# A change to a kernel

A Trainium2 kernel in Tile. Each change is traced through the code before it is run; then its result is given, and at the end why.

## The inputs

From the reference program:

~~~python
D_MODEL = 2048
BATCH = 1
SEQ = 256
DEPTH = 2
DEC_BATCH = 1
DEC_SEQ = 512
PAST_LEN = 128
N_BRANCH = 4
W_BR = D_MODEL // N_BRANCH
D_MIX = N_BRANCH * W_BR
H_GDN = 4
DK_GDN = W_BR // H_GDN
GDN_CONV = 5
GDN_CHUNK = 64
H_DIFF = 4
DV_DIFF = W_BR // H_DIFF
DQK_DIFF = DV_DIFF // 2
ROT_DIM = DQK_DIFF // 4
ROPE_THETA = 500000.0
Q_BLOCK = 128
CONV_W = 3
H_MEM = 4
D_MEM_HEAD = W_BR // H_MEM
N_MEM = 256
EPS = 1e-6
IN_SPLITS = (3 * W_BR, 2 * H_GDN, 2 * H_GDN, W_BR,
             W_BR, W_BR, W_BR, W_BR,
             W_BR, W_BR, W_BR, W_BR,
             W_BR, W_BR)
IN_COLS = sum(IN_SPLITS)
IN_SPLIT_IDX = tuple(int(i) for i in np.cumsum(IN_SPLITS)[:-1])
kernel_name = 'hybrid_gdn_diffattn_shortconv_memory_encoder'
_drawn_inputs = setup_inputs
def setup_inputs(seed: int = 0) -> dict:
    key = jax.random.key(seed)
    ks = jax.random.split(key, 20)
    nrm = jax.random.normal
    dt = jnp.exp(jax.random.uniform(ks[10], (DEPTH, 2, H_GDN), minval=math.log(1e-3), maxval=math.log(1e-1)))
    return {
        'x_prompt': nrm(ks[0], (BATCH, SEQ, D_MODEL), jnp.float32),
        'x_sample': nrm(ks[1], (DEC_BATCH, DEC_SEQ, D_MODEL), jnp.float32),
        'mem_prompt': nrm(ks[2], (BATCH, N_MEM, D_MODEL), jnp.float32),
        'mem_sample': nrm(ks[3], (DEC_BATCH, N_MEM, D_MODEL), jnp.float32),
        'norm_pre': 1.0 + 0.01 * nrm(ks[4], (DEPTH, D_MODEL), jnp.float32),
        'norm_post': 1.0 + 0.01 * nrm(ks[5], (DEPTH, D_MODEL), jnp.float32),
        'norm_mem': 1.0 + 0.01 * nrm(ks[6], (DEPTH, D_MODEL), jnp.float32),
        'w_in': nrm(ks[7], (DEPTH, D_MODEL, IN_COLS), jnp.float32) * D_MODEL ** -0.5,
        'gdn_conv': nrm(ks[8], (DEPTH, GDN_CONV, 3 * W_BR), jnp.float32) * GDN_CONV ** -0.5,
        'gdn_A_log': jnp.log(jax.random.uniform(ks[9], (DEPTH, 2, H_GDN), minval=1.0, maxval=16.0)),
        'gdn_dt_bias': jnp.log(jnp.expm1(dt)),
        'gdn_norm': 1.0 + 0.01 * nrm(ks[11], (DEPTH, DK_GDN), jnp.float32),
        'diff_lambda': 0.1 * nrm(ks[12], (DEPTH, 4, DQK_DIFF), jnp.float32),
        'diff_norm': 1.0 + 0.01 * nrm(ks[13], (DEPTH, DV_DIFF), jnp.float32),
        'conv_w': nrm(ks[14], (DEPTH, CONV_W, W_BR), jnp.float32) * CONV_W ** -0.5,
        'w_mem_kv': nrm(ks[15], (DEPTH, D_MODEL, 2 * W_BR), jnp.float32) * D_MODEL ** -0.5,
        'w_out': nrm(ks[16], (DEPTH, D_MIX, D_MODEL), jnp.float32) * D_MIX ** -0.5,
    }
def setup_inputs(seed=0):
    import zlib
    import numpy as np
    out = dict(_drawn_inputs(seed))
    spreads = {}
    factors = {'norm_pre': 2.798,
     'norm_post': 4.923,
     'norm_mem': 42.136,
     'gdn_norm': 189.685,
     'diff_norm': 200.0,
     'diff_lambda': 3.959}
    for name, (base, spread) in spreads.items():
        noise = np.random.default_rng([zlib.crc32(name.encode()), seed]).standard_normal(out[name].shape)
        drawn = base * np.exp(spread * noise) if base else spread * noise
        out[name] = __import__('jax').numpy.asarray(drawn.astype(out[name].dtype))
    for name, factor in factors.items():
        out[name] = (out[name] * factor).astype(out[name].dtype)
    return out
~~~

## The kernel

This version passes the check below. Parts that the changes do not touch are left out, as marked.

~~~python
import math
from contextlib import ExitStack
import numpy as np
import concourse.bass as bass
import concourse.tile as tile
from concourse import mybir
F32 = mybir.dt.float32
F32R = mybir.dt.float32r
I32 = mybir.dt.int32
AF = mybir.ActivationFunctionType
ALU = mybir.AluOpType
AX = mybir.AxisListType
PSUM = bass.MemoryType.PSUM
DRAM = bass.MemoryType.DRAM
P = 128
D = 2048
KT = D // P
NS, NP = 512, 256
T = NS + NP
NCH = T // P
DEPTH = 2
NMEM = 256
EPS = 1e-6
GROUPS = ((0, NS, 0, 4), (NS, NP, 4, 2))
COL = dict(aq=0, ak=512, av=1024, az=1552, bq=2064, bk=2576, bv=3088, bz=3600,
           cb=4112, cc=4624, cx=5136, cz=5648, mq=6160, mz=6672)
DECO, BETO = 1536, 1544
PARTS = dict(A=("ak", "aq", "av", "az"), B=("bq", "bk", "bv", "bz"), C=("cc", "cx", "cb", "cz"), M=("mq", "mz"))
def unit_order():
    u = [(p, h) for h in range(3) for g in "ABCM" for p in PARTS[g]]
    return u + [(p, 3) for p in PARTS["A"] + PARTS["B"] + ("cc", "cx", "mq", "mz", "cb", "cz")]
UNITS = unit_order()
UIDX = {u: i for i, u in enumerate(UNITS)}
NU = len(UNITS)
YORD = [0, 4, 8, 12, 1, 5, 9, 13, 2, 6, 10, 14, 3, 7, 15, 11]
NSLOT = 24
TICK = 0.6
class Job:
    def __init__(self, src, segs, out, done=None, ready=None, wscale=None, start=None):
        self.src, self.segs, self.out, self.done, self.ready = src, segs, out, done, ready
        self.wscale, self.start = wscale, start
        self.w = [None] * 4
class Task:
    def __init__(self, gen):
        self.gen, self.need, self.wait = gen, 0, 0
class Trunk:
    def __init__(self, ctx, tc, io):
        self.ctx, self.tc, self.nc, self.io = ctx, tc, tc.nc, io
        self.uid = 0
        self.cst = ctx.enter_context(tc.tile_pool(name="cst", bufs=1))
        self.hp = ctx.enter_context(tc.tile_pool(name="hp", bufs=KT))
        self.wp = ctx.enter_context(tc.tile_pool(name="wp", bufs=3))
        self.sm = ctx.enter_context(tc.tile_pool(name="sm", bufs=2))
        self.pp = ctx.enter_context(tc.tile_pool(name="pp", bufs=2, space=PSUM))
        self.ps = ctx.enter_context(tc.tile_pool(name="ps", bufs=4, space=PSUM))
        self.dr = ctx.enter_context(tc.tile_pool(name="dr", bufs=2, space=DRAM))
        self.tasks = []
        self.jobs = []
    def nm(self, s):
        self.uid += 1
        return f"{s}_{self.uid}"
    def small(self, m, tag, bufs=None):
        return self.sm.tile([P, m], F32, tag=tag, name=self.nm(tag), bufs=bufs)
    def psl(self):
        return self.ps.tile([P, 512], F32, tag="s", name=self.nm("s"))
    def ppt(self):
        return self.pp.tile([P, 1024], F32, tag="pp", name=self.nm("pp"))
    def sc(self, name="t"):
        return self.wk.tile([P, 774], F32, tag="t", name=self.nm(name), bufs=NSLOT)
    def sc3(self, name="t"):
        return self.sc(name)[:, :T].rearrange("p (n c) -> p n c", n=NCH)
    def hslot(self, g):
        return self.hp.tile([P, 2, GROUPS[g][1]], F32R, tag=f"h{g}", name=self.nm(f"h{g}"))
    def spawn(self, gen, front=False):
        t = Task(gen)
        if front:
            self.tasks.insert(0, t)
        else:
            self.tasks.append(t)
    def tick(self):
        room = 4
        for t in list(self.tasks):
            if t.wait > 0:
                t.wait -= 1
                continue
            if t.need > room:
                continue
            room -= t.need
            try:
                r = next(t.gen)
            except StopIteration:
                self.tasks.remove(t)
                continue
            t.need, t.wait = r if isinstance(r, tuple) else (r or 0, 0)
    def until(self, cond):
        n = 0
        while not cond():
            self.tick()
            n += 1
            assert n < 2000, "a task waits for something that never comes"
    def wload(self, i):
        if i < len(self.quarters):
            job, q = self.quarters[i]
            rf = self.wp.tile([P, 4, P], F32, tag="raw", name=self.nm("raw"))
            self.nc.sync.dma_start(rf, job.src[:, 4 * q:4 * q + 4, :])
            job.w[q] = rf
    def wsplit(self, i):
        if i >= len(self.quarters):
            return
        nc = self.nc
        job, q = self.quarters[i]
        rf = job.w[q]
        hi = self.wp.tile([P, 4, P], F32R, tag="hi", name=self.nm("hi"))
        lo = self.wp.tile([P, 4, P], F32R, tag="lo", name=self.nm("lo"))
        if job.wscale is None:
            nc.scalar.copy(hi, rf)
            nc.vector.tensor_tensor(lo, rf, hi.bitcast(F32), ALU.subtract)
        else:
            for j in range(4):
                w = job.wscale[:, 4 * q + j:4 * q + j + 1]
                nc.scalar.activation(hi[:, j, :], rf[:, j, :], AF.Copy, scale=w)
                nc.vector.scalar_tensor_tensor(lo[:, j, :], rf[:, j, :], w, hi[:, j, :].bitcast(F32),
                                               ALU.mult, ALU.subtract)
        job.w[q] = (hi, lo)
    def run_jobs(self):
        nc = self.nc
        self.quarters = [(job, q) for job in self.jobs for q in range(4)]
        for i in range(3):
            self.wload(i)
        for i in range(2):
            self.wsplit(i)
        work = 1.0
        for i, (job, q) in enumerate(self.quarters):
            if q == 0 and job.start is not None:
                job.start()
            if work >= TICK or q == 0:
                self.tick()
                work = 0.0
            work += sum(GROUPS[g][1] for g in job.segs) / T
            self.wload(i + 3)
            self.wsplit(i + 2)
            if job.ready is not None:
                self.until(lambda: job.ready(q))
            if q == 0:
                job.ps = job.out()
            hi, lo = job.w[q]
            for j in range(4):
                k = 4 * q + j
                for w, x in ((hi, 0), (hi, 1), (lo, 0)):
                    for g in job.segs:
                        o, n = GROUPS[g][:2]
                        nc.tensor.matmul(job.ps[:, o:o + n], w[:, j, :], job.H[g][k][:, x, :],
                                         start=(k == 0 and w is hi and x == 0), stop=(k == KT - 1 and w is lo))
            if q == 3 and job.done is not None:
                job.done(job.ps)
        self.until(lambda: not self.tasks)
    def job(self, src, segs, out, H, **kw):
        j = Job(src, segs, out, **kw)
        j.H = H
        self.jobs.append(j)
        return j
    def load_consts(self):
        nc, io, cst = self.nc, self.io, self.cst
        def ld(name, shape, src):
            t = cst.tile(shape, F32, name=name)
            nc.gpsimd.dma_start(t, src)
            return t
        self.nmem = cst.tile([P, DEPTH, KT], F32, name="nmem_s")
        nc.scalar.dma_start(self.nmem, io["nmem"])
        m = ld("masks_s", [P, 6, P], io["masks"])
        self.ident, self.LE, self.GT, self.GE, self.LT, self.ones = (m[:, i, :] for i in range(6))
        self.npre = ld("npre_s", [P, DEPTH, KT], io["npre"])
        self.npost = ld("npost_s", [P, DEPTH, KT], io["npost"])
        self.ropeC = ld("ropeC", [P, NS], io["rope_c"])
        self.ropeS = ld("ropeS", [P, NS], io["rope_s"])
        self.gconv = ld("gconv_s", [P, DEPTH, 12, 5], io["gconv"])
        self.cconv = ld("cconv_s", [P, DEPTH, 4, 3], io["cconv"])
        self.gn = ld("gnorm_s", [P, DEPTH], io["gnorm"])
        self.dn = ld("dnorm_s", [P, DEPTH], io["dnorm"])
        self.dtb = ld("dtb_s", [P, DEPTH, 8], io["dtb"].partition_broadcast(P))
        self.alog = ld("alog_s", [P, DEPTH, 8], io["alog"].partition_broadcast(P))
    def params(self):
        nc, cst = self.nc, self.cst
        lpt, prt = self.sc("lp"), self.sc("lpr")
        lp = lpt[:, 0:512].rearrange("p (l a c) -> p l a c", l=DEPTH, a=4)
        pr = prt[:, 0:256].rearrange("p (l a c) -> p l a c", l=DEPTH, a=2)
        nc.gpsimd.dma_start(lp, self.io["dlam"].partition_broadcast(P))
        self.gnw = cst.tile([P, DEPTH], F32, name="gnw")
        nc.vector.tensor_scalar(self.gnw, self.gn, 0.5, None, ALU.mult)
        self.dnw = cst.tile([P, DEPTH], F32, name="dnw")
        self.nA = cst.tile([P, DEPTH, 8], F32, name="nA")
        nc.scalar.activation(self.nA, self.alog, AF.Exp)
        nc.vector.tensor_scalar(self.nA, self.nA, -1.0, None, ALU.mult)
        self.nlam = cst.tile([P, DEPTH], F32, name="nlam")
        sm = cst.tile([P, DEPTH, 2], F32, name="lamsm")
        for l in range(DEPTH):
            li = 0.8 - 0.6 * math.exp(-0.3 * l)
            nc.vector.tensor_scalar(self.dnw[:, l:l + 1], self.dn[:, l:l + 1], 0.5 * (1.0 - li), None, ALU.mult)
            for j in range(2):
                nc.vector.tensor_tensor(pr[:, l, j, :], lp[:, l, 2 * j, :], lp[:, l, 2 * j + 1, :], ALU.mult)
        nc.vector.tensor_reduce(sm, pr, AX.X, ALU.add)
        nc.scalar.activation(sm, sm, AF.Exp)
        for l in range(DEPTH):
            li = 0.8 - 0.6 * math.exp(-0.3 * l)
            nc.vector.tensor_tensor(self.nlam[:, l:l + 1], sm[:, l, 1:2], sm[:, l, 0:1], ALU.subtract)
            nc.vector.tensor_scalar(self.nlam[:, l:l + 1], self.nlam[:, l:l + 1], -li, None, ALU.add)
    def rsqrt(self, s, m, tag="rs"):
        nc = self.nc
        y = self.small(m, tag + "y")
        t = self.small(m, tag + "t")
        nc.vector.tensor_scalar(y.bitcast(I32), s.bitcast(I32), 1, None, ALU.logical_shift_right)
        nc.vector.tensor_scalar(y.bitcast(I32), y.bitcast(I32), -1, 0x5F3759DF, ALU.mult, ALU.add)
        for _ in range(3):
            nc.vector.tensor_tensor(t, y, y, ALU.mult)
            nc.vector.scalar_tensor_tensor(t, t, -0.5, s, ALU.mult, ALU.mult)
            nc.vector.scalar_tensor_tensor(y, t, 1.5, y, ALU.add, ALU.mult)
        return y
    def rstd_rows(self, acc, off, width, out):
        nc = self.nc
        nch = width // P
        yield 1
        ps = self.psl()
        for n in range(nch):
            nc.tensor.matmul(ps[:, n:n + 1], acc[:, off + n * P:off + (n + 1) * P], self.ones[:, 0:1])
        s = self.small(nch, "nbs")
        nc.vector.tensor_scalar(s, ps[:, :nch], 1.0 / D, EPS, ALU.mult, ALU.add)
        y = self.rsqrt(s, nch, "nb")
        dgt = self.sc("dg")
        dg = dgt[:, :width].rearrange("p (n c) -> p n c", n=nch)
        nc.vector.tensor_tensor(dg, self.ident.unsqueeze(1).to_broadcast([P, nch, P]),
                                y.unsqueeze(2).to_broadcast([P, nch, P]), ALU.mult)
        yield 2
        for o in range(0, width, 512):
            w = min(512, width - o)
            pb = self.psl()
            nc.tensor.matmul(pb[:, :w], self.ones, dgt[:, o:o + w])
            nc.scalar.copy(out[:, off + o:off + o + w], pb[:, :w])
    def split(self, slot, t):
        nc = self.nc
        nc.scalar.copy(slot[:, 0, :], t)
        nc.vector.tensor_tensor(slot[:, 1, :], t, slot[:, 0, :].bitcast(F32), ALU.subtract)
    def memory_jobs(self):
        nc, io = self.nc, self.io
        W = 2 * NMEM
        self.kTd = [self.dr.tile([P, 4, W], F32, tag=f"kTd{l}", name=f"kTd{l}", bufs=1) for l in range(DEPTH)]
        self.vd = [self.dr.tile([P, 4, 512], F32, tag=f"vd{l}", name=f"vd{l}", bufs=1) for l in range(DEPTH)]
        H = [[], None]
        self.mem_rb, self.kv_done = None, 0
        def load():
            acc = self.sc("macc")
            mt = []
            for k in range(KT):
                t = self.sc("mem")[:, :W]
                nc.sync.dma_start(t, io["memT"][k * P:(k + 1) * P, :])
                mt.append(t)
            for q in range(4):
                for k in range(4 * q, 4 * q + 4):
                    s = self.hslot(0)
                    H[0].append(s)
                    if k % 2:
                        nc.vector.tensor_copy(s[:, 0, :], mt[k])
                        nc.gpsimd.tensor_tensor(s[:, 1, :], mt[k], s[:, 0, :].bitcast(F32), ALU.subtract)
                    else:
                        self.split(s, mt[k])
                yield 0
            for k in range(KT):
                if k == 0:
                    nc.scalar.activation(acc[:, :W], mt[k], AF.Square)
                elif k % 2:
                    sq = self.sc("msq")[:, :W]
                    nc.gpsimd.tensor_tensor(sq, mt[k], mt[k], ALU.mult)
                    nc.vector.tensor_tensor(acc[:, :W], acc[:, :W], sq, ALU.add)
                else:
                    sq = self.sc("msq")[:, :W]
                    nc.scalar.activation(sq, mt[k], AF.Square)
                    nc.gpsimd.tensor_tensor(acc[:, :W], acc[:, :W], sq, ALU.add)
                if k % 8 == 7:
                    yield 0
            rb = self.sc("mrb")
            yield from self.rstd_rows(acc, 0, W, rb)
            self.mem_rb = rb
            yield 0
            self.params()
        def evac(l, c):
            def done(ps):
                def go():
# ... lines 287 to 291 left out
                    if c < 4:
                        yield 0
                        nc.sync.dma_start(self.kTd[l][:, c, :], t[:, :W])
                        return
                    yield 1
# ... lines 297 to 301 left out
                    yield 0
                    nc.sync.dma_start(self.vd[l][:, :, (c - 4) * P:(c - 3) * P],
                                      t2[:, :W].rearrange("p (m c) -> p m c", m=4))
                self.spawn(go(), front=True)
            return done
        self.spawn(load())
        for l in range(DEPTH):
            for c in range(8):
                last = l == DEPTH - 1 and c == 7
                self.job(io["wkv"][l, c], (0,), self.ppt, H, done=evac(l, c), wscale=self.nmem[:, l, :],
                         ready=lambda q, i=8 * l + c: len(H[0]) >= 4 * q + 4 and self.kv_done >= i - 1,
                         start=(lambda: self.spawn(self.first_sample())) if last else
                               ((lambda: self.spawn(self.first_x())) if l == 0 and c == 2 else None))
    def first_x(self):
        nc, io = self.nc, self.io
        acc = self.sc("xacc")
        xs = self.xs = []
        self.x_rb = None
        for k in range(KT):
            t = self.sc("x")[:, :T]
            nc.sync.dma_start(t, io["xT"][k * P:(k + 1) * P, :])
            xs.append(t)
            if k % 2:
                yield 0
        for k in range(KT):
            if k == 0:
                nc.scalar.activation(acc[:, :T], xs[k], AF.Square)
            else:
                sq = self.sc("xsq")[:, :T]
                nc.scalar.activation(sq, xs[k], AF.Square)
                nc.gpsimd.tensor_tensor(acc[:, :T], acc[:, :T], sq, ALU.add)
            yield 0
        rb = self.sc("xrb")
        yield from self.rstd_rows(acc, 0, T, rb)
        yield 0
        for k in range(KT):
            nc.vector.scalar_tensor_tensor(xs[k], xs[k], self.npre[:, 0, k:k + 1], rb[:, :T], ALU.mult, ALU.mult)
            s = self.hslot(1)
            self.split(s, xs[k][:, NS:T])
            self.Hl[0][1].append(s)
            yield 0
        self.x_rb = rb
    def first_sample(self):
        for q in range(4):
            yield 0
            while self.x_rb is None:
                yield 0
            for k in range(4 * q, 4 * q + 4):
                s = self.hslot(0)
                self.split(s, self.xs[k][:, 0:NS])
                self.Hl[0][0].append(s)
    def decay_weights(self, l):
        nc = self.nc
        rawt = self.sc("dbraw")
        raw = rawt[:, 0:KT * 16].rearrange("p (k c) -> p k c", k=KT)
        nc.sync.dma_start(raw, self.io["wdb"][l])
        yield 0
        wt = self.wk.tile([P, 774], F32R, tag="t", name=self.nm("dbw"), bufs=NSLOT)
        w = self.dbw = wt[:, 0:KT * 32].rearrange("p (k c) -> p k c", k=KT)
        nc.scalar.copy(w[:, :, 0:16], raw)
        nc.vector.tensor_tensor(w[:, :, 16:32], raw, w[:, :, 0:16].bitcast(F32), ALU.subtract)
    def decay_products(self, l, g, H):
        nc, w = self.nc, self.dbw
        o, n = GROUPS[g][:2]
        ps = self.psl()
        for k in range(KT):
            for x in range(2):
                nc.tensor.matmul(ps[:32, :n], w[:, k, :], H[g][k][:, x, :],
                                 start=(k == 0 and x == 0), stop=(k == KT - 1 and x == 1))
        if self.dT is None:
            self.dT = self.sc("dT")
        nc.scalar.copy(self.dT[:32, o:o + n], ps[:32, :n])
# ... lines 374 to 393 left out
        be = self.small(8 * NCH, "be4", 2).rearrange("p (e n) -> p e n", e=8)
# ... lines 395 to 414 left out
    def gate(self, ps):
        nc = self.nc
        g = self.sc("gate")
        nc.scalar.activation(g[:, :T], ps[:, :T], AF.Tanh, scale=0.5)
        nc.vector.scalar_tensor_tensor(g[:, :T], g[:, :T], 1.0, ps[:, :T], ALU.add, ALU.mult)
        return g
    def head_norm_out(self, o, c, w, st, l, yi):
# ... lines 422 to 427 left out
        yield 0
        if c is not None:
            c2 = self.small(NCH, "c2")
            nc.vector.tensor_tensor(c2, c, c, ALU.mult)
            nc.vector.tensor_tensor(so, so, c2, ALU.mult)
        nc.vector.tensor_scalar(so, so, 1.0 / P, EPS, ALU.mult, ALU.add)
        r = self.rsqrt(so, NCH, "hn")
        if c is not None:
            nc.vector.tensor_tensor(r, r, c, ALU.mult)
        nc.gpsimd.tensor_tensor(o, o, r.unsqueeze(2).to_broadcast([P, NCH, P]), ALU.mult)
        while "g" not in st:
            yield 0
        g = st["g"]
# ... lines 441 to 443 left out
        for off, ln, n0, nn in GROUPS:
# ... lines 445 to 448 left out
        for (off, ln, n0, nn), pt in zip(GROUPS, pts):
            nc.vector.scalar_tensor_tensor(y[:, off:off + ln], pt[:, :ln], w, g[:, off:off + ln], ALU.mult, ALU.mult)
        yield from self.store_y(l, yi, y)
    def store_y(self, l, yi, y):
        yield 0
        self.nc.sync.dma_start(self.yd[yi], y[:, :T])
        self.ydone.add((l, yi))
    def gdn_conv(self, l, ti, ps, dst, st, flag):
# ... lines 457 to 461 left out
        nc.scalar.copy(cb[:, 516:772], ps[:, 512:768])
        acc = self.sc("cva")
        a = acc[:, 0:770]
        w = self.gconv[:, l, ti, :]
        nc.vector.tensor_scalar(a, cb[:, 0:770], w[:, 0:1], None, ALU.mult)
# ... lines 467 to 471 left out
        for (off, ln, n0, nn), s in zip(GROUPS, (0, 514)):
            nc.vector.scalar_tensor_tensor(
                dst[:, n0:n0 + nn, :], cb[:, s:s + ln].rearrange("p (n c) -> p n c", n=nn), 1.0,
                acc[:, s:s + ln].rearrange("p (n c) -> p n c", n=nn), ALU.add, ALU.mult)
        st[flag] = dst
    def A(self, l, h):
        st = {}
        def conv(flag, ti):
            return lambda ps: self.spawn(self.gdn_conv(l, ti, ps, self.sc3("a" + flag), st, flag), front=True)
        def gate(ps):
            def go():
                st["g"] = self.gate(ps)
                yield 0
            self.spawn(go(), front=True)
        return dict(ak=(lambda: self.spawn(self.gdn(l, h, st)), conv("k", 4 + h)), aq=(None, conv("q", h)),
                    av=(None, conv("v", 8 + h)), az=(None, gate))
    def gdn(self, l, h, st):
        nc = self.nc
        while l not in self.dec:
            yield 0
        dec = self.dec[l]
# ... lines 493 to 499 left out
        A = []
        for d in range(2):
# ... lines 502 to 511 left out
            A.append(a)
        while "k" not in st:
            yield 0
        k = st["k"]
# ... lines 516 to 519 left out
        for off, ln, n0, nn in GROUPS:
# ... lines 521 to 535 left out
        U = []
        for d in range(2):
            nc.vector.tensor_tensor(nD[:, d, :], dec["be"][:, 2 * h + d, :], rk2, ALU.mult)
# ... lines 539 to 543 left out
        yield 0
        while "q" not in st:
            yield 0
        q = st["q"]
# ... lines 548 to 563 left out
        for off, ln, n0, nn in GROUPS:
# ... lines 565 to 573 left out
        nc.vector.tensor_scalar(cq, rq, P ** -0.5, None, ALU.mult)
        while "v" not in st:
            yield 0
        v = st["v"]
        yield 2
        nv = self.sc3("nv")
        for off, ln, n0, nn in GROUPS:
# ... lines 581 to 583 left out
            nc.vector.tensor_tensor(nv[:, n0:n0 + nn, :], pt[:, :ln].rearrange("p (n c) -> p n c", n=nn),
                                    nE[:, n0:n0 + nn].unsqueeze(2).to_broadcast([P, nn, P]), ALU.mult)
        while "inv" not in st:
            yield 0
        o = self.sc3("ao")
        yield from self.gdn_scan(h, dec, k, q, ktok, nv, U, A, nD, nDR, o)
        yield from self.head_norm_out(o, cq, self.gnw[:, l:l + 1], st, l, h)
    def gdn_inverse(self, wt, st):
        nc, wk = self.nc, self.wk
# ... lines 593 to 600 left out
        ud = self.dr.tile([2, NCH, P, 32], F32, tag="ud", name=self.nm("ud"))
        nc.sync.dma_start(ud.rearrange("d n p c -> p d n c"), cd)
        yield 0
        ul = wk.tile([48, 32, 32], F32, tag="ul", name=self.nm("ul"), bufs=1)
        nc.sync.dma_start(ul, ud.rearrange("d n (b r) c -> (d n b) r c", b=4))
        tl = self.sc("tl")[:48]
        yield 0
# ... lines 608 to 619 left out
        xd = self.dr.tile([2, NCH, P, 32], F32, tag="xd", name=self.nm("xd"))
        nc.sync.dma_start(xd.rearrange("d n (b r) c -> (d n b) r c", b=4), ul)
        yield 0
        c2t = self.sc("c2")
        c2 = c2t[:, :2 * NCH * 32].rearrange("p (d n c) -> p d n c", d=2, n=NCH)
        nc.sync.dma_start(c2, xd.rearrange("d n p c -> p d n c"))
        yield 0
        ct = self.sc("ct")
# ... lines 628 to 644 left out
        for n in range(NCH):
            for d, R, C in pairs:
                rhs = c2[b32[R], 0, n, :] if d == 0 else ct[b32[R], n, :]
                nc.tensor.matmul(z3[b32[C], n, :], wt[d][b32[R], n, b32[C]], rhs)
        zt = self.sc("z")
# ... lines 650 to 669 left out
        for n in range(NCH):
            for d in range(2):
                R, C = h64[d], h64[1 - d]
# ... lines 673 to 679 left out
        for n in range(NCH):
            for d in range(2):
                R, C = h64[d], h64[1 - d]
                nc.tensor.matmul(w3[R, n, :], z[C, n, :], wt[d][C, n, C])
        for d in range(2):
            R, C = h64[d], h64[1 - d]
            nc.vector.tensor_copy(wt[d][R, :, C], w3[R])
        st["inv"] = True
    def gdn_scan(self, h, dec, k, q, ktok, nv, W, A, nD, nDR, o):
        nc, wk = self.nc, self.wk
        chains = [(0, [0, 1, 2, 3]), (1, [3, 2, 1, 0]), (0, [4, 5]), (1, [5, 4])]
        S = [None] * 4
        seen = set()
        def add_o(n, src, sc=None):
            if n not in seen:
                if sc is None:
                    nc.vector.tensor_copy(o[:, n, :], src)
                else:
                    nc.vector.tensor_scalar(o[:, n, :], src, sc, None, ALU.mult)
                seen.add(n)
            elif sc is None:
                nc.vector.tensor_tensor(o[:, n, :], o[:, n, :], src, ALU.add)
            else:
                nc.vector.scalar_tensor_tensor(o[:, n, :], src, sc, o[:, n, :], ALU.mult, ALU.add)
        def quad(name):
            return self.sc(name)[:, 0:512].rearrange("p (a c) -> p a c", a=4)
        for step in range(4):
            act = [(ci, d, ch[step], step == len(ch) - 1) for ci, (d, ch) in enumerate(chains) if step < len(ch)]
            r = {}
            if step == 0:
                for ci, d, n, _ in act:
                    r[ci] = nv[:, n, :]
            else:
                yield 2
                rt = quad("r")
# ... lines 715 to 730 left out
            for ci, d, n, _ in act:
                nc.tensor.matmul(pb[:, ci * P:(ci + 1) * P], W[d][:, n, :], r[ci])
            for ci, d, n, last in act:
                nc.scalar.activation(xt[:, ci, :], pb[:, ci * P:(ci + 1) * P], AF.Copy, scale=nD[:, d, n:n + 1])
                if not last:
                    nc.vector.tensor_scalar(xrt[:, ci, :], pb[:, ci * P:(ci + 1) * P], nDR[:, d, n:n + 1], None, ALU.mult)
            yield 2
            pc = {}
            for i in range(0, len(act), 2):
                pt = self.psl()
                for j, (ci, d, n, last) in enumerate(act[i:i + 2]):
                    pc[ci] = pt[:, j * 256:(j + 1) * 256]
                    if not last:
                        nc.tensor.matmul(pc[ci][:, P:2 * P], ktok[:, n, :], xrt[:, ci, :])
                    nc.tensor.matmul(pc[ci][:, 0:P], A[d][:, n, :], xt[:, ci, :])
            for ci, d, n, last in act:
                if last:
                    continue
                src = pc[ci][:, P:2 * P]
                if step == 0:
                    S[ci] = wk.tile([P, P], F32, tag=f"S{ci}", name=self.nm("S"), bufs=1)
                    nc.vector.tensor_copy(S[ci], src)
                else:
                    nc.vector.scalar_tensor_tensor(S[ci], S[ci], dec["eT"][:, 2 * h + d, n:n + 1], src,
                                                   ALU.mult, ALU.add)
# ... lines 756 to 762 left out
        for off, ln, _, _ in GROUPS:
            nc.gpsimd.tensor_tensor(t[:, off:off + ln], t[:, off:off + ln], self.ropeC[:, :ln], ALU.mult)
        yield 0
        for off, ln, _, _ in GROUPS:
# ... lines 767 to 772 left out
        st = {}
        def qk(flag, scale):
            def done(ps):
                def go():
                    t = self.sc("b" + flag)
                    nc.scalar.activation(t[:, :T], ps[:, :T], AF.Copy, scale=scale)
                    yield 0
                    yield from self.rope(t[:, :T])
                    st[flag] = t
                self.spawn(go(), front=True)
            return done
        def vdone(ps):
            def go():
                vT = self.sc("vT")
                nc.scalar.copy(vT[:, :T], ps[:, :T])
                yield 2
                v = self.sc3("bv")
                for off, ln, n0, nn in GROUPS:
                    pt = self.psl()
                    for n in range(nn):
                        nc.tensor.transpose(pt[:, n * P:(n + 1) * P], vT[:, (n0 + n) * P:(n0 + n + 1) * P], self.ident)
                    nc.scalar.copy(v[:, n0:n0 + nn, :].rearrange("p n c -> p (n c)"), pt[:, :ln])
                st["v"] = v
            self.spawn(go(), front=True)
        def gate(ps):
            def go():
                st["g"] = self.gate(ps)
                yield 0
            self.spawn(go(), front=True)
        return dict(bq=(lambda: self.spawn(self.diff(l, h, st)), qk("q", 0.125)), bk=(None, qk("k", 1.0)),
                    bv=(None, vdone), bz=(None, gate))
    def diff(self, l, h, st):
        while "k" not in st or "q" not in st:
            yield 0
        o = self.sc3("bo")
        st["n"] = 0
        t = Task(self.diff_group(l, GROUPS[0], st, o))
        self.tasks.append(t)
        yield from self.diff_group(l, GROUPS[1], st, o)
        while st["n"] < 2:
            yield 0
        yield from self.head_norm_out(o, None, self.dnw[:, l:l + 1], st, l, 4 + h)
    def diff_group(self, l, group, st, o):
        nc = self.nc
        q, k = st["q"], st["k"]
        off, ln, n0, nn = group
        for qb in range(nn):
# ... lines 820 to 823 left out
            E = [self.sc("E")[:, :ln] for _ in range(2)]
# ... lines 825 to 840 left out
            PT = self.sc("PT")
            nc.scalar.copy(PT[:, :ln], pt[:, :ln])
            while "v" not in st:
                yield 0
            yield 1
# ... lines 846 to 852 left out
    def M(self, l, h):
        nc = self.nc
        st = {}
        def start():
            kv = [self.sc("mk")[:, :2 * NMEM], self.sc("mv")[:, :512].rearrange("p (m c) -> p m c", m=4)]
            nc.sync.dma_start(kv[0], self.kTd[l][:, h, :])
            nc.sync.dma_start(kv[1], self.vd[l][:, :, h * P:(h + 1) * P])
            st["kv"] = kv
        def qdone(ps):
            def go():
                q = self.sc("mq")
                nc.scalar.copy(q[:, :T], ps[:, :T])
                st["q"] = q
                yield 0
            self.spawn(go(), front=True)
            self.spawn(self.mem(l, h, st))
        def gate(ps):
            def go():
                st["g"] = self.gate(ps)
                yield 0
            self.spawn(go(), front=True)
        return dict(mq=(start, qdone), mz=(None, gate))
    def mem(self, l, h, st):
        nc = self.nc
        scale = P ** -0.5
        while "q" not in st:
            yield 0
        q, (kT, v) = st["q"], st["kv"]
        y = None
        for p in range(3):
            g = 0 if p < 2 else 1
            yield 1
            pt = self.psl()
# ... lines 886 to 907 left out
            PT = self.sc("mPT")
            nc.scalar.copy(PT[:, :512], pq)
            while "g" not in st:
                yield 0
            yield 1
# ... lines 913 to 920 left out
    def C(self, l, i):
        nc = self.nc
        st = {}
        def cc(ps):
            def go():
                st["c"] = self.sc("cc")
                nc.scalar.copy(st["c"][:, :T], ps[:, :T])
                yield 0
            self.spawn(go(), front=True)
        def cx(ps):
            def go():
# ... lines 932 to 936 left out
                yield 0
                acc = st["a"] = self.sc("ca")
                a = acc[:, 0:769]
                w = self.cconv[:, l, i, :]
                nc.vector.tensor_scalar(a, cb[:, 0:769], w[:, 0:1], None, ALU.mult)
                for t in (1, 2):
                    nc.vector.scalar_tensor_tensor(a, cb[:, t:t + 769], w[:, t:t + 1], a, ALU.mult, ALU.add)
            self.spawn(go(), front=True)
        def cbd(ps):
            def go():
                y, acc = self.sc("cy"), st.pop("a")
                nc.vector.scalar_tensor_tensor(y[:, 0:NS], ps[:, 0:NS], 0.5, acc[:, 0:NS], ALU.mult, ALU.mult)
                nc.vector.scalar_tensor_tensor(y[:, NS:T], ps[:, NS:T], 0.5, acc[:, 513:769], ALU.mult, ALU.mult)
                st["y"] = y
                yield 0
            self.spawn(go(), front=True)
        def cz(ps):
            def go():
                g = self.gate(ps)
                y = st.pop("y")
                nc.vector.tensor_tensor(y[:, :T], y[:, :T], g[:, :T], ALU.mult)
                yield from self.store_y(l, 8 + i, y)
            self.spawn(go(), front=True)
        return dict(cc=(None, cc), cx=(None, cx), cb=(None, cbd), cz=(None, cz))
    def layer_jobs(self, l, first):
        io = self.io
        heads = {}
        H = self.Hl[l]
        self.Y[l] = [[], []]
        def part(name, h):
            g = name[0].upper()
            if (g, h) not in heads:
                heads[g, h] = getattr(self, g)(l, h)
            return heads[g, h][name]
        pss = {}
        def grab(i):
            def get():
                if i not in pss:
                    pss[i] = self.ppt()
                return pss[i]
            return get
        for gi, g in enumerate(first):
            for i in range(2):
                n, h = UNITS[i]
                s, d = part(n, h)
                def start(s=s, gi=gi, g=g, i=i):
                    if gi == 0 and i == 0:
                        self.yd = [self.dr.tile([P, T], F32, tag=f"y{k}", name=self.nm("y"), bufs=1) for k in range(KT)]
                        if s is not None:
                            s()
                    if i == 0:
                        if gi == 0:
                            self.spawn(self.decay_weights(l))
                            self.tick()
                            self.tick()
                        self.until(lambda: len(H[g]) == KT)
                        self.decay_products(l, g, H)
                        if gi == 1:
                            self.spawn(self.decays(l), front=True)
                self.job(io["wu"][l, i], (g,), grab(i), H, start=start, done=d if gi == 1 else None,
                         ready=lambda q, g=g: len(H[g]) >= 4 * q + 4)
        for i in range(2, NU):
            n, h = UNITS[i]
            s, d = part(n, h)
            if i == NU - 1:
                assert s is None
                s = lambda: self.spawn(self.y_split(l, 0))
            self.job(io["wu"][l, i], (0, 1), self.ppt, H, start=s, done=d)
        self.out_jobs(l)
    def y_split(self, l, g):
        nc = self.nc
        off, ln = GROUPS[g][:2]
        yield 0
        for i, yi in enumerate(YORD):
            while (l, yi) not in self.ydone:
                yield 0
            t = self.sc("yl")
            nc.sync.dma_start(t[:, :ln], self.yd[yi][:, off:off + ln])
            s = self.hslot(g)
            self.split(s, t[:, :ln])
            self.Y[l][g].append(s)
            if i % 4 == 3:
                yield 0
    def out_jobs(self, l):
        nc, io = self.nc, self.io
        Y = self.Y[l]
        st = dict(ys=[None] * KT, acc=None)
        def evac(m, g):
            off, ln = GROUPS[g][:2]
            def done(ps):
                def go():
                    if st["ys"][m] is None:
                        st["ys"][m] = self.sc("ys")
                    if st["acc"] is None:
                        st["acc"] = self.sc("acc")
                    y, acc = st["ys"][m][:, off:off + ln], st["acc"][:, off:off + ln]
                    nc.vector.tensor_copy(y, ps[:, off:off + ln])
                    if m == 0:
                        nc.scalar.activation(acc, ps[:, off:off + ln], AF.Square)
                    else:
                        sq = self.sc("osq")[:, :ln]
                        nc.scalar.activation(sq, ps[:, off:off + ln], AF.Square)
                        nc.gpsimd.tensor_tensor(acc, acc, sq, ALU.add)
                    if m == KT - 1:
                        self.spawn(self.finish(l, g, st))
                    yield 0
                self.spawn(go(), front=True)
            return done
        for g in range(2):
            for m in range(KT):
                start = None
                if g == 0 and m == 1:
                    start = lambda: self.spawn(self.y_split(l, 1))
                self.job(io["wo"][l, m], (g,), self.ppt, Y, start=start, done=evac(m, g),
                         ready=lambda q, g=g: len(Y[g]) >= 4 * q + 4)
    def finish(self, l, g, st):
        nc, io = self.nc, self.io
        last = l == DEPTH - 1
        off, ln = GROUPS[g][:2]
        ys = [y[:, off:off + ln] for y in st["ys"]]
        xin = io["xT"] if l == 0 else self.xd
        xout = io["yT"] if last else self.xd
        rb = self.sc("orb")
        xs = {}
        def load(m):
            if m < KT:
                xs[m] = self.sc("xl")[:, :ln]
                nc.sync.dma_start(xs[m], xin[m * P:(m + 1) * P, off:off + ln])
        load(0)
        load(1)
        yield from self.rstd_rows(st["acc"], off, ln, rb)
        yield 0
        acc = None if last else self.sc("acc2")
        for m in range(KT):
            load(m + 2)
            nc.vector.scalar_tensor_tensor(ys[m], ys[m], self.npost[:, l, m:m + 1], rb[:, off:off + ln],
                                           ALU.mult, ALU.mult)
            (nc.vector if m % 2 else nc.gpsimd).tensor_tensor(ys[m], ys[m], xs.pop(m), ALU.add)
            nc.sync.dma_start(xout[m * P:(m + 1) * P, off:off + ln], ys[m])
            if not last:
                a = acc[:, off:off + ln]
                if m == 0:
                    nc.scalar.activation(a, ys[m], AF.Square)
                else:
                    sq = self.sc("fsq")[:, :ln]
                    nc.scalar.activation(sq, ys[m], AF.Square)
                    nc.gpsimd.tensor_tensor(a, a, sq, ALU.add)
            if m % 2:
                yield 0
        if last:
            return
        rb = self.sc("orb2")
        yield from self.rstd_rows(acc, off, ln, rb)
        yield 0
        for m in range(KT):
            nc.vector.scalar_tensor_tensor(ys[m], ys[m], self.npre[:, l + 1, m:m + 1], rb[:, off:off + ln],
                                           ALU.mult, ALU.mult)
            s = self.hslot(g)
            self.split(s, ys[m])
            self.Hl[l + 1][g].append(s)
            if m % 2:
                yield 0
    def run(self):
        tc, nc = self.tc, self.nc
        self.dec, self.Y, self.ydone, self.dT = {}, {}, set(), None
        self.xd = self.dr.tile([D, T], F32, tag="xd2", name="xd2", bufs=1)
        self.Hl = [[[], []] for _ in range(DEPTH)]
        with tc.tile_pool(name="wk", bufs=1) as wk:
            self.wk = wk
            with tc.manual_schedule():
                self.load_consts()
                self.memory_jobs()
                for l in range(DEPTH):
                    self.layer_jobs(l, (1, 0) if l == 0 else (0, 1))
                self.run_jobs()
def body(tc, io):
    with ExitStack() as ctx:
        Trunk(ctx, tc, io).run()
def host_arrays(x_prompt, x_sample, mem_prompt, mem_sample, norm_pre, norm_post, norm_mem, w_in, gdn_conv,
                gdn_A_log, gdn_dt_bias, gdn_norm, diff_lambda, diff_norm, conv_w, w_mem_kv, w_out):
    def f(a):
        return np.asarray(a)
    def c(a):
        return np.ascontiguousarray(a)
    def cols(w, o, n):
        return w[:, o:o + n].reshape(KT, P, n).transpose(1, 0, 2)
    w_in, w_kv, w_o = f(w_in), f(w_mem_kv), f(w_out)
    a = {}
    a["xT"] = c(np.concatenate([f(x_sample)[0].T, f(x_prompt)[0].T], axis=1))
    a["memT"] = c(np.concatenate([f(mem_sample)[0].T, f(mem_prompt)[0].T], axis=1))
    a["wu"] = np.stack([np.stack([cols(w_in[l], COL[n] + P * h, P) for n, h in UNITS]) for l in range(DEPTH)])
    db = [DECO + 4 * d + h for h in range(4) for d in range(2)] + [BETO + 4 * d + h for h in range(4) for d in range(2)]
    a["wdb"] = c(w_in[:, :, db].reshape(DEPTH, KT, P, 16).transpose(0, 2, 1, 3))
    a["wkv"] = np.stack([np.stack([cols(w_kv[l], P * i, P) for i in range(8)]) for l in range(DEPTH)])
    rows = np.concatenate([np.arange(P) + P * k for k in YORD])
    a["wo"] = np.stack([np.stack([cols(w_o[l][rows], P * i, P) for i in range(KT)]) for l in range(DEPTH)])
    for n, v in (("npre", norm_pre), ("npost", norm_post), ("nmem", norm_mem)):
        a[n] = c(f(v).reshape(DEPTH, KT, P).transpose(2, 0, 1))
    a["gconv"] = c(f(gdn_conv).reshape(DEPTH, 5, 12, P).transpose(3, 0, 2, 1))
    a["cconv"] = c(f(conv_w).reshape(DEPTH, 3, 4, P).transpose(3, 0, 2, 1))
    a["gnorm"] = c(f(gdn_norm).T)
    a["dnorm"] = c(f(diff_norm).T)
    a["dtb"] = c(f(gdn_dt_bias).transpose(0, 2, 1).reshape(DEPTH, 8))
    a["alog"] = c(f(gdn_A_log).transpose(0, 2, 1).reshape(DEPTH, 8))
    a["dlam"] = c(f(diff_lambda))
    i = np.arange(P)
    t, s = i[:, None], i[None, :]
    a["masks"] = c(np.stack([t == s, t <= s, t > s, t >= s, t < s, t >= 0 * s], axis=1).astype(np.float32))
    inv = (500000.0 ** (-np.arange(0, 16, 2, dtype=np.float64) / 16)).astype(np.float32)
    ang = (np.arange(NS, dtype=np.float32)[None, :] * inv[:, None]).astype(np.float64)
    rc, rs = np.ones((P, NS), np.float32), np.zeros((P, NS), np.float32)
    for j in (0, 64):
        rc[j:j + 8] = rc[j + 8:j + 16] = np.cos(ang)
        rs[j:j + 8] = -np.sin(ang)
        rs[j + 8:j + 16] = np.sin(ang)
    a["rope_c"], a["rope_s"] = rc, rs
    return a
def build(arrays):
    import concourse.bacc as bacc
    nc = bacc.Bacc("TRN2", target_bir_lowering=False, num_devices=1)
    io = {n: nc.dram_tensor(n, a.shape, mybir.dt.from_np(a.dtype), kind="ExternalInput").ap() for n, a in arrays.items()}
    io["yT"] = nc.dram_tensor("yT", (D, T), F32, kind="ExternalOutput").ap()
    with tile.TileContext(nc) as tc:
        body(tc, io)
    return nc
def kernel(**inputs):
    from concourse import bass_utils
    arrays = host_arrays(**inputs)
    nc = build(arrays)
    res = bass_utils.run_bass_kernel_spmd(nc, [arrays], core_ids=[0])
    yT = np.asarray(res.results[0]["yT"])
    y_sample = np.ascontiguousarray(yT[:, :NS].T)[None]
    y_prompt = np.ascontiguousarray(yT[:, NS:].T)[None]
    return y_prompt, y_sample
~~~

## The check

Each version is built for the chip and then run in the instruction-level simulator with its race detector on. The run must end, and the outputs must be finite and agree with the reference within bounds. A version can fail by a data race, a semaphore race, a deadlock, NaN or inf, wrong values, a read of memory that it has not written, or a refusal by the build. The simulator fills memory that was never written with NaN and refuses most reads of bytes that still belong to an earlier tile. Tile gives a tile its slot at its first write; tiles of one tag take their slots in the order in which the code first writes them, while other ready work may be reordered; a deadlock over slots is found when the kernel is built.

## Change 1, to the kernel above

~~~diff
--- before.py
+++ after.py
@@ -33,7 +33,8 @@
 UIDX = {u: i for i, u in enumerate(UNITS)}
 NU = len(UNITS)
 YORD = [0, 4, 8, 12, 1, 5, 9, 13, 2, 6, 10, 14, 3, 7, 15, 11]
-NSLOT = 24
+NSLOT = 22
+NW = 4
 TICK = 0.6
 class Job:
     def __init__(self, src, segs, out, done=None, ready=None, wscale=None, start=None):
@@ -49,7 +50,7 @@
         self.uid = 0
         self.cst = ctx.enter_context(tc.tile_pool(name="cst", bufs=1))
         self.hp = ctx.enter_context(tc.tile_pool(name="hp", bufs=KT))
-        self.wp = ctx.enter_context(tc.tile_pool(name="wp", bufs=3))
+        self.wp = ctx.enter_context(tc.tile_pool(name="wp", bufs=NW))
         self.sm = ctx.enter_context(tc.tile_pool(name="sm", bufs=2))
         self.pp = ctx.enter_context(tc.tile_pool(name="pp", bufs=2, space=PSUM))
         self.ps = ctx.enter_context(tc.tile_pool(name="ps", bufs=4, space=PSUM))
@@ -125,9 +126,9 @@
     def run_jobs(self):
         nc = self.nc
         self.quarters = [(job, q) for job in self.jobs for q in range(4)]
-        for i in range(3):
+        for i in range(NW):
             self.wload(i)
-        for i in range(2):
+        for i in range(NW - 1):
             self.wsplit(i)
         work = 1.0
         for i, (job, q) in enumerate(self.quarters):
@@ -137,8 +138,8 @@
                 self.tick()
                 work = 0.0
             work += sum(GROUPS[g][1] for g in job.segs) / T
-            self.wload(i + 3)
-            self.wsplit(i + 2)
+            self.wload(i + NW)
+            self.wsplit(i + NW - 1)
             if job.ready is not None:
                 self.until(lambda: job.ready(q))
             if q == 0:
@@ -1056,7 +1057,9 @@
         ys = [y[:, off:off + ln] for y in st["ys"]]
         xin = io["xT"] if l == 0 else self.xd
         xout = io["yT"] if last else self.xd
-        rb = self.sc("orb")
+        if "rb" not in st:
+            st["rb"] = self.sc("orb")
+        rb = st["rb"]
         xs = {}
         def load(m):
             if m < KT:
@@ -1066,13 +1069,14 @@
         load(1)
         yield from self.rstd_rows(st["acc"], off, ln, rb)
         yield 0
-        acc = None if last else self.sc("acc2")
+        acc = st["acc"]
         for m in range(KT):
             load(m + 2)
             nc.vector.scalar_tensor_tensor(ys[m], ys[m], self.npost[:, l, m:m + 1], rb[:, off:off + ln],
                                            ALU.mult, ALU.mult)
             (nc.vector if m % 2 else nc.gpsimd).tensor_tensor(ys[m], ys[m], xs.pop(m), ALU.add)
-            nc.sync.dma_start(xout[m * P:(m + 1) * P, off:off + ln], ys[m])
+            if m:
+                nc.sync.dma_start(xout[(m - 1) * P:m * P, off:off + ln], ys[m - 1])
             if not last:
                 a = acc[:, off:off + ln]
                 if m == 0:
@@ -1083,9 +1087,9 @@
                     nc.gpsimd.tensor_tensor(a, a, sq, ALU.add)
             if m % 2:
                 yield 0
+        nc.sync.dma_start(xout[D - P:D, off:off + ln], ys[KT - 1])
         if last:
             return
-        rb = self.sc("orb2")
         yield from self.rstd_rows(acc, off, ln, rb)
         yield 0
         for m in range(KT):
~~~

### Trace

1. The hunks, in order.
 - `NSLOT = 22`, `NW = 4`: tag `t` of pool `wk` (tiles [P, 774] F32) loses two slots.
 - `wp` gets `bufs=NW`: tags `raw`, `hi`, `lo` go from 3 to 4 slots.
 - The prologue of `run_jobs` loads 4 quarters and splits 3.
 - The loop calls `wload(i + NW)` and `wsplit(i + NW - 1)`.
 - `finish`: `rb` becomes `st["rb"]`, one tile for both groups of a layer.
 - `finish`: `acc` is `st["acc"]` instead of a new `acc2`.
 - `finish`: the store of `ys[m]` moves one trip later, as a store of `ys[m - 1]`; the last row block is stored after the loop.
 - `finish`: `orb2` is removed, so the second `rstd_rows` writes the shared `rb`.

2. Space. A `t` slot is 774 * 4 = 3096 bytes per partition; two fewer free 6192. Each weight tile is 4 * 128 * 4 = 2048 bytes; three more add 6144. The total shrinks by 48 bytes before padding, and padding 3096 to a multiple of 32 only enlarges what is freed. The space fits.

3. Weight pipeline. Do four slots hold the new lead? The prologue writes raw 0..3 and splits 0..2. Trip 0 writes raw 4, after raw 0 was last read by `wsplit(0)`, then splits 3, giving hi/lo 0..3 in four slots. Trip 1 splits 4, reusing the slot of quarter 0, whose last matmul was issued in trip 0. In a middle trip i, split i+3 replaces i-1. At the end both functions return on `len(self.quarters)`. Every reuse has its release earlier in the code. For `wscale` jobs, `nmem` is loaded in `load_consts` before `run_jobs`. These accesses close.

4. Shared `acc`: is a column overwritten while needed? Group 0 uses columns 0:512, group 1 uses 512:768. In `finish`, `rstd_rows(st["acc"], off, ln, rb)` reads a range and only afterwards does `nc.scalar.activation(a, ys[m], AF.Square)` at m == 0 overwrite that same range. Tile tracks the write after read. Group 1's evacuation touches the other columns. Values are right. For `last`, `acc` is not rewritten.

5. Shared `rb`: the second `rstd_rows` overwrites `rb[:, off:off + ln]` after the last multiply of the first loop, and group 1 has its own columns. Values are right here too. The tile's life changes, though: first written in group 0's `finish`, last read in group 1's `finish`.

6. Stores. Trip m stores block m-1, so trips 1..15 store 0..14 and `xout[D - P:D, ...]` stores block 15. Every row is stored once. The later `scalar_tensor_tensor(ys[m], ...)` rewrites `ys[m]` after its store in program order, a dependency Tile tracks.

7. Slots of tag `t`: do 22 cover the live tiles? The task schedule matters. In group 1's output jobs of layer 0, `work` rises 256/768 = 0.333 per quarter, so ticks fall on q 0 and q 2: at least 2 * 16 = 32. Group 0's `finish` takes about 3 ticks to reach its loop, 8 for it, 3 for the second `rstd_rows`, 8 for the last loop. It is done before those 32 end, so `H[0]` of layer 1 is full.

8. After group 1's last output job, the first job of layer 1 runs `start`. It spawns `gdn`, which yields on `while l not in self.dec`, then `decay_weights`, and calls `self.tick()` twice.
 - First tick: the evacuation of m = 15, group 1, runs and spawns `finish(0, 1, st)` at the end of the list; `decay_weights` loads `dbraw`. `list(self.tasks)` is a copy, so `finish` waits for the next tick.
 - Second tick: `decay_weights` writes `dbw` and ends; `dbraw` is dead. `finish` runs `load(0)` and `load(1)`, then yields inside `rstd_rows`.
 - `self.until(lambda: len(H[g]) == KT)` holds at once by step 7, and `decay_products(l, 0, H)` writes `dT`.

9. The tick in `run_jobs` that follows, at q 0, resumes `rstd_rows`. It reads `acc` and then writes `dgt = self.sc("dg")`. Live tiles before that write:
 - `ys`: 16, each read by group 1's loops still to come.
 - `acc`: 1, since its group 1 columns are rewritten and read again in the loop.
 - `rb`: 1, held since group 0 and used again by group 1.
 - `xl`: 2, read only in trips m = 0 and 1.
 - `dbw`: 1, read again by `decay_products` for group 1.
 - `dT`: 1, written again there. The lines of `decays` are partly left out, but whether or not they renew `dT` between layers, one tile is live here.

 The sum is 22. `dg` would be the 23rd.

10. Can any of the 22 be freed before `dg`? `ys`, `acc`, `rb` and `xl` all have uses after `rb` is refilled, and that refill is the matmul on `dgt[:, o:o + w]`. `dbw` and `dT` wait for `decay_products(l, 1, H)`, issued only after `self.until(lambda: len(H[1]) == KT)`; those tiles come from the end of this very `finish`. Every holder depends on `dg`, and `dg` needs a holder's slot. That is a cycle.

11. Does the same count agree with the passing code's 24? There `acc` dies with the matmuls of `rstd_rows`, and group 1's `orb` is not yet written at `dg`: 16 + 1 + 2 + 1 + 1 + 1 = 22. In its loop: 16 + `orb` + `acc2` + 3 `xl` + `dbw` + `dT` = 23. Both fit 24. In the changed code the loop also reaches 16 + 1 + 1 + 3 + 1 + 1 = 23, so reuse of `acc` and `rb` saved nothing at this point and a second place exceeds 22.

12. Is an earlier overrun possible? In group 0's `finish` of layer 0 the loop holds 16 + `acc` + `rb` + 3 `xl` = 21, which fits; `osq` lives within one step while only two `xl` remain. Peaks inside the head tasks depend on left-out lines (gdn, mem, diff_group and others) and cannot be totalled; an overrun there would be of the same kind.

13. Weighing. The weight lead, the shared columns and the shifted stores are sound. The 23rd live tile at `dg` in group 1's `finish` of layer 0 follows from printed lines and the fixed tick order. The build is expected to find a deadlock over the slots of tag `t` before any value is computed.

Verdict before the run: it deadlocks (chance of passing: 4 in 100).

### Result

The version deadlocked.

~~~text
DeadlockException: Deadlock detected!
Tile dg_2624_15645 (needed by I-15646, InstTensorTensor from kernel.py::231) is waiting for a slot of tag 't' of pool 'wk' (bufs=22); all of that tag's slots are held by acc_2057_12843, dT_2619_15625, dbw_2615_15585, orb_2322_14133, xl_2616_15588, xl_2617_15590, ys_2056_12842, ys_2095_12979, ys_2118_13077, ys_2133_13155, ys_2148_13233, ys_2163_13311, ys_2178_13389, ys_2193_13467, ys_2208_13545, ys_2223_13623, ys_2238_13701, ys_2253_13779, ys_2268_13857, ys_2283_13935, ys_2298_14013, ys_2313_14091.
If the tiles on a line above must be live at the same time, raise bufs= for their tag or give some of them another tag.
  line 1169, in kernel: nc = build(arrays)
  line 1163, in build: with tile.TileContext(nc) as tc:
~~~

## Trying a fix

Steps 9 to 11 found this: the message's 22 holders are 16 ys, acc, orb, two xl, dbw and dT, and dg is refused. The loop's 23 must shrink too. One xl of lead instead of two mends both places.

~~~diff
--- before.py
+++ after.py
@@ -1067,10 +1067,9 @@
                 nc.sync.dma_start(xs[m], xin[m * P:(m + 1) * P, off:off + ln])
         load(0)
-        load(1)
         yield from self.rstd_rows(st["acc"], off, ln, rb)
         yield 0
         acc = st["acc"]
         for m in range(KT):
-            load(m + 2)
+            load(m + 1)
             nc.vector.scalar_tensor_tensor(ys[m], ys[m], self.npost[:, l, m:m + 1], rb[:, off:off + ln],
                                            ALU.mult, ALU.mult)
~~~

At dg the count becomes 16 ys + acc + orb + one xl + dbw + dT + dg = 22. In the loop two xl replace dg and one xl, again 22; fsq comes after one xl has had its last read, so it also fits. No slot is spare, but each transient's last reader stands earlier in the code. Space is unchanged. Layer 1's head tasks rest partly on left-out lines and remain the main risk. Chance of passing: 87 in 100.

The patched version passed the check.

The run confirms that the two edits together end the slot deadlock at `NSLOT = 22`, and that no left-out task of layer 1 stops the build either. It does not prove either edit alone, and the patched version was not run on a chip. The patch cures the fault and keeps the whole change. It gives up one trip of lead in the `xl` loads of every `finish`.

## Why change 1 failed

A tile needs a free slot of its tag at its first write, and the build stops when every holder's release stands behind that write. The rule comes from the stated check and the message. Before the change, `NSLOT = 24` covered the largest count of these lines, the loop's 23. At `dg` the count was lower: `acc`, already one tile for both groups, had its last use in the matmuls of group 1's `rstd_rows`, and group 1's own `orb` was not yet written. The sharing keeps both tiles live at `dg`. The slot count alone would already be too low, because the loop needs 23 slots with separate tiles as well.

On a chip. The build stops while the instructions are being ordered, so no program exists and nothing reaches a chip.

The trace in hindsight. The forecast was right, and steps 9 and 10 decided it. One number is false: step 11's first sum for the passing code, 22, still counts `acc`, which the same step says has died by `dg`; the count there is 21, and the verdict does not rest on it. The message settles the doubt in step 9 over `dT`: one such tile is live. It also settles step 12's open doubt for this build: no left-out head task of layer 0 stopped it earlier. The second place, step 11's loop with 23 tiles, was never reached in the failing version; in the patched version that loop holds 22, exactly the slots there are.

To carry over. When a change lowers a tag's slot count or lengthens the life of one of its tiles, recount the live tiles of that tag at each first write the change can affect. Here that includes tiles of the next layer already started, and the shared tiles that now stay live through the second group's run.
